# A change to a kernel

A Trainium2 kernel in Tile. Each change is traced through the code before it is run; then its result is given, and at the end why.

## The inputs

From the reference program:

~~~python
D_MODEL = 1024
BATCH = 1
SEQ = 512
DEPTH = 1
CTX_LEN = 256
GRID_W = 64
N_BRANCHES = 2
EPS = 1e-6
F32 = jnp.float32
DN_HEADS = 8
DN_DK = 128
DN_DV = 128
DN_CONV = 5
DN_CHUNK = 64
MLA_HEADS = 8
MLA_Q_RANK = 384
MLA_KV_RANK = 256
MLA_NOPE = 128
MLA_ROPE = 64
MLA_QK_DIM = MLA_NOPE + MLA_ROPE
MLA_V = 128
Q_BLOCK = 128
ROPE_BASE = 10000.0
N_EXPERTS = 16
EC_CAPACITY = 2
EXPERT_FF = 1408
DN_QKV_DIM = 2 * DN_HEADS * DN_DK + DN_HEADS * DN_DV
OFF_Z = DN_QKV_DIM
OFF_ALPHA = OFF_Z + DN_HEADS * DN_DV
OFF_BETA = OFF_ALPHA + 2 * DN_HEADS
OFF_CQ = OFF_BETA + 2 * DN_HEADS
OFF_CKV = OFF_CQ + MLA_Q_RANK
OFF_KROPE = OFF_CKV + MLA_KV_RANK
OFF_GATE = OFF_KROPE + MLA_ROPE
D_IN = OFF_GATE + N_BRANCHES * D_MODEL
IN_OFFSETS = (OFF_Z, OFF_ALPHA, OFF_BETA, OFF_CQ, OFF_CKV, OFF_KROPE, OFF_GATE)
kernel_name = "hybrid_deltanet_mla_ec_moe_dit_block"
_drawn_inputs = setup_inputs
def setup_inputs(seed: int = 0) -> dict:
    key = jax.random.key(seed)
    ks = jax.random.split(key, 26)
    d = D_MODEL
    nrm = lambda k, shape, scale: jax.random.normal(k, shape, F32) * scale
    gain = lambda k, n: 1.0 + 0.02 * jax.random.normal(k, (DEPTH, n), F32)
    dt = jnp.exp(jax.random.uniform(ks[10], (DEPTH, 2, DN_HEADS), F32, math.log(1e-3), math.log(1e-1)))
    return {
        'x': nrm(ks[0], (BATCH, SEQ, d), 1.0),
        'c': nrm(ks[1], (BATCH, d), 1.0),
        'ctx': nrm(ks[2], (BATCH, CTX_LEN, d), 1.0),
        'c_ctx': nrm(ks[3], (d,), 1.0),
        'ada_w': nrm(ks[4], (DEPTH, d, 6 * d), d ** -0.5),
        'ada_b': nrm(ks[5], (DEPTH, 6 * d), 0.02),
        'norm1_g': gain(ks[6], d),
        'norm2_g': gain(ks[7], d),
        'w_in': nrm(ks[8], (DEPTH, d, D_IN), d ** -0.5),
        'conv_w': nrm(ks[9], (DEPTH, DN_CONV, DN_QKV_DIM), DN_CONV ** -0.5),
        'a_log': jnp.log(jax.random.uniform(ks[11], (DEPTH, 2, DN_HEADS), F32, 1.0, 16.0)),
        'dt_bias': dt + jnp.log(-jnp.expm1(-dt)),
        'dn_norm_g': gain(ks[12], DN_DV),
        'w_out_a': nrm(ks[13], (DEPTH, DN_HEADS * DN_DV, d), (DN_HEADS * DN_DV) ** -0.5),
        'q_a_norm_g': gain(ks[14], MLA_Q_RANK),
        'w_uq': nrm(ks[15], (DEPTH, MLA_Q_RANK, MLA_HEADS * MLA_QK_DIM), MLA_Q_RANK ** -0.5),
        'kv_a_norm_g': gain(ks[16], MLA_KV_RANK),
        'w_ukv': nrm(ks[17], (DEPTH, MLA_KV_RANK, MLA_HEADS * (MLA_NOPE + MLA_V)), MLA_KV_RANK ** -0.5),
        'q_norm_g': gain(ks[18], MLA_QK_DIM),
        'k_norm_g': gain(ks[19], MLA_QK_DIM),
        'w_out_b': nrm(ks[20], (DEPTH, MLA_HEADS * MLA_V, d), (MLA_HEADS * MLA_V) ** -0.5),
        'w_o': nrm(ks[21], (DEPTH, d, d), d ** -0.5),
        'router_w': nrm(ks[22], (DEPTH, d, N_EXPERTS), d ** -0.5),
        'w_gate': nrm(ks[23], (DEPTH, N_EXPERTS, d, EXPERT_FF), d ** -0.5),
        'w_up': nrm(ks[24], (DEPTH, N_EXPERTS, d, EXPERT_FF), d ** -0.5),
        'w_down': nrm(ks[25], (DEPTH, N_EXPERTS, EXPERT_FF, d), EXPERT_FF ** -0.5),
    }
def setup_inputs(seed=0):
    import zlib
    import numpy as np
    out = dict(_drawn_inputs(seed))
    spreads = {}
    factors = {'norm1_g': 3.512,
     'norm2_g': 2.926,
     'dn_norm_g': 4.648,
     'q_a_norm_g': 8.0,
     'kv_a_norm_g': 8.0,
     'q_norm_g': 8.0,
     'k_norm_g': 8.0}
    for name, (base, spread) in spreads.items():
        noise = np.random.default_rng([zlib.crc32(name.encode()), seed]).standard_normal(out[name].shape)
        drawn = base * np.exp(spread * noise) if base else spread * noise
        out[name] = jnp.asarray(drawn.astype(out[name].dtype))
    for name, factor in factors.items():
        out[name] = (out[name] * factor).astype(out[name].dtype)
    return out
~~~

## The kernel

This version passes the check below. Parts that the changes do not touch are left out, as marked.

~~~python
import math
from contextlib import ExitStack
from itertools import chain
import numpy as np
import concourse.bass as bass
import concourse.tile as tile
from concourse import mybir
from concourse._compat import with_exitstack
F32 = mybir.dt.float32
F32R = mybir.dt.float32r
BF16 = mybir.dt.bfloat16
AF = mybir.ActivationFunctionType
OP = mybir.AluOpType
AX = mybir.AxisListType
PSUM = bass.MemoryType.PSUM
DRAM = bass.MemoryType.DRAM
P = 128
D = 1024
KT = 8
SEQ = 512
CTX = 256
TOK = SEQ + CTX
NH = 8
EPS = 1e-6
RANK_Q = 384
RANK_KV = 256
ROPE = 64
QKD = 192
NE = 16
CAP = 64
FF = 1408
C_Q, C_K, C_V, C_Z, C_AL, C_CQ, C_CKV, C_KR, C_GT = 0, 1024, 2048, 3072, 4096, 4128, 4512, 4768, 4832
PRM = dict(yh=2, ne=2, me=7, eb=5, xl=4, zr=3.5, ring=(3, 1, 2, 6, 7, 8, 0, 4, 5), d3=3, ma=1, s3=1, r3=1.5, p0=40, h0=41, jc=100, c1=5, c2=1, ql=7, ql2=1, xe='ddap', p2=1, pin=7, qb=1, sl=0, wb=2, da=3, rb=3, mf=0, wv=1, yl=14, ai=4, am=130, ph=112, pp=113, va=110, sc=120, ld=1.22, la=1.0, lm=1.44, cm=1.03, stop=0, seed=None, gc=(0, 0, 4, 16, 16), ch=3, hp=0, rk=20, rz=30, rc=40, rg=25, ra=45, aa=2, lat=1.0, zp=1, gpre=1, ahead=6, rgate=10)
STEP_F = [4, 5, 0, 1, 2, 3]
STEP_B = [5, 4, 3, 2, 1, 0]
_COLS = {}
# ... lines 37 to 39 left out
    parts = [
        ("ident", (p == f)),
        ("nh", np.full((P, 1), -0.5)),
        ("half", np.full((P, 1), 0.5)),
        ("ones", np.ones((P, P))),
        ("nsel16", -1.0 * (p % 32 == np.arange(NE)[None, :])),
# ... lines 46 to 69 left out
CONST = _const_array()
class _Job:
    def __init__(self, gen, after, lock):
        self.gen, self.after, self.need, self.guard = gen, list(after), lock, None
        self.done, self.ready, self.holds = False, 0.0, False
class _Emit:
    def __init__(self):
        self.jobs, self.clock, self.owner = [], 0.0, None
    def add(self, rank, gen, after=(), lock=False):
        j = _Job(gen, after, lock)
        j.rank = rank
        self.jobs.append(j)
        self.jobs.sort(key=lambda x: x.rank)
        return j
# ... lines 84 to 114 left out
    def until(self, *jobs):
        while any(not j.done for j in jobs):
            self.step()
def mm3(nc, out, wh, wl, xh, xl, first, last):
    nc.tensor.matmul(out, wh, xh, start=first, stop=False)
    nc.tensor.matmul(out, wh, xl, start=False, stop=False)
    nc.tensor.matmul(out, wl, xh, start=False, stop=last)
class _Pinned:
    def __init__(self, tc, engine):
        self._tc, self._e = tc, engine
    def __getattr__(self, name):
        f = getattr(self._e, name)
        return lambda *a, **kw: self._tc.keep_in_program_order(f(*a, **kw))
@with_exitstack
def hybrid_block(ctx: ExitStack, tc: tile.TileContext, I, out, dbg=None):
    nc = tc.nc
    dbg = dbg or {}
    def tap(name, ap):
        if name in dbg:
            nc.sync.dma_start(dbg[name], ap)
    def opened(**kw):
        cm = tc.tile_pool(bufs=1, **kw)
        return cm.__enter__(), lambda: cm.__exit__(None, None, None)
    def kept(**kw):
        return ctx.enter_context(tc.tile_pool(bufs=1, **kw))
    LATE = dict(reuse_waits="tile")
    NCST = _COLS["cos"][0]
    cp = kept(name="cp")
    ce, ce_close = opened(name="ce")
    sm_cm = tc.tile_pool(name="sm", bufs=2)
    sm = sm_cm.__enter__()
    dr = kept(name="dr", space=DRAM)
    st_cm = tc.tile_pool(name="st", bufs=2)
    st = st_cm.__enter__()
# ... lines 149 to 152 left out
    def pmm(shape, name):
        return ps.tile(shape, F32, tag="mm", name=name, bufs=2)
    flip = [0]
    def ptr(shape, name):
        flip[0] ^= 1
        return ps.tile(shape, F32, tag=f"t{flip[0]}", name=name)
    def pdn(shape, name):
        return psd.tile(shape, F32, tag="dn", name=name, bufs=4)
    CUT = [0, _COLS["half"][1], _COLS["iota"][1], NCST]
    csts = [pool.tile([P, b - a], F32, name=f"cst{i}") for i, (pool, a, b) in enumerate(zip((cp, cp, ce), CUT, CUT[1:]))]
    nc.sync.dma_start(csts[0], I["cst"][:, 0:CUT[1]])
    def K(n):
        a, b = _COLS[n]
        i = sum(a >= c for c in CUT[1:])
        return csts[i][:, a - CUT[i]:b - CUT[i]]
    ident = K("ident")
    ya_d = [dr.tile([2 * P, SEQ], F32, name=f"ya_d{p}") for p in range(4)]
    yb_d = [dr.tile([2 * P, SEQ], F32, name=f"yb_d{p}") for p in range(4)]
    ma_d = dr.tile([D, SEQ], F32, name="ma_d")
    cq_d = dr.tile([RANK_Q, SEQ], F32, name="cq_d")
    ckv_d = dr.tile([RANK_KV, TOK], F32, name="ckv_d")
    gt_d = dr.tile([2 * D, SEQ], F32, name="gt_d")
    mod_d = dr.tile([2, D], F32, name="mod_d")
    def rsqrt(out_ap, in_ap, scale):
        nc.gpsimd.tensor_scalar(out_ap, in_ap, scale, EPS, op0=OP.mult, op1=OP.add)
        nh = K("nh")
        for _ in range(len(out_ap.shape) - 2):
            nh = nh.unsqueeze(2)
        nc.gpsimd.tensor_tensor(out_ap, out_ap, nh.to_broadcast(list(out_ap.shape)), op=OP.pow)
    cl = ce.tile([P, KT, 32], F32, name="cl")
# ... lines 183 to 186 left out
    abw = gp.tile([P, KT, 96], F32, name="abw")
    alv = gp.tile([P, 2, 16], F32, name="alv")
    vw, vw_close = opened(name="vw")
    vr, vr_close = opened(name="vr")
    VR = vr.tile([P, 2, P], F32, name="VR")
    xn = []
    for t in range(6):
        xt = vw.tile([P, D], F32, name=f"xt{t}")
        src = I["x"][0, t * P:(t + 1) * P, :] if t < 4 else I["ctx"][0, (t - 4) * P:(t - 3) * P, :]
        nc.sync.dma_start(xt, src)
        xn.append(xt)
    row = 0
    VOFF = {}
# ... lines 200 to 210 left out
    ss0 = vr.tile([P, 6], F32, name="ss0")
    junk0 = st.tile([P, D], BF16, tag="whi", name="junk0")
    XT = vr.tile([P, KT, TOK], F32, name="XT")
    VT = cp.tile([P, row], F32, name="VT")
    CW = ce.tile([P, 120], F32, name="CW")
    V = lambda n: VT[:, VOFF[n][0]:VOFF[n][1]]
    CWv = CW.rearrange("p (t f) -> p t f", t=5)
    mods = {}
    def ada(q, raw_tile, banks, ahead):
        raws, pa = [], []
        def load(n):
            for k in range(len(raws), min(KT, n)):
                raw = raw_tile(f"aw{q}_{k}")
                nc.sync.dma_start(raw, I["ada_w"][0, k * P:(k + 1) * P, q * D:(q + 1) * D])
                raws.append(raw)
        for k0 in (0, 4):
# ... lines 227 to 241 left out
        r = cp.tile([P, KT, 2], F32, name=f"mod{q}")
        b0 = VOFF["ada_b"][0] + q * KT
        for k0 in (0, 4):
# ... lines 245 to 251 left out
        yield 0.9, 1, None if q in (2, 5) else "-"
        if q in (2, 5):
            pr = banks([KT, P], f"pr{q}")
            rc = ce.tile([P, KT], F32, name=f"rc{q}")
            nc.vector.tensor_copy(rc, r[:, :, 0])
            nc.tensor.transpose(pr, rc, ident)
            rr = ce.tile([KT, P], F32, name=f"rr{q}")
# ... lines 259 to 261 left out
    def load_split(src, kt, m, name, lo_eng=None, tiles=None):
        raw, wh, wl = tiles or (st.tile([P, kt, m], F32, tag="raw", name=f"raw_{name}", **RAW),
                                st.tile([P, kt, m], F32R, tag="whi", name=f"wh_{name}", **WB),
                                st.tile([P, kt, m], F32R, tag="wlo", name=f"wl_{name}", **WB))
        issued[name] = nc.sync.dma_start(raw, src).ins
        nc.scalar.activation(wh, raw, AF.Copy)
        (lo_eng or nc.gpsimd).tensor_sub(wl, raw, wh.bitcast(F32))
        return wh, wl
    em = _Emit()
    em.tc = tc
    NB = 4
    TE, SE, VE, GP = (_Pinned(tc, e) for e in (nc.tensor, nc.scalar, nc.vector, nc.gpsimd))
    HT = [hp.tile([P, 2, 2, 2, SEQ], F32R, tag=f"h{i}", name=f"ht{i}") for i in range(2)]
    HT = [HT[i // 2][:, i % 2] for i in range(NB)]
    HC = hq.tile([P, 3, 2, 2, CTX], F32R, tag="V", name="hc0")
    HC = [HC[:, i] for i in range(3)] + [hq.tile([P, 2, 2, CTX], F32R, tag="QN", name="hc1")]
    hx = lambda k, l: HT[k // 2][:, k % 2, l]
    hc = lambda k, l: HC[k // 2][:, k % 2, l]
    SEG = ((slice(0, 512), 0), (slice(512, TOK), 1))
    md = ce.tile([P, NB, 2, 2, 2], F32, name="md")
    gs1 = ce.tile([P, NB, 2, 2], F32, name="gs1")
    FIRST = (("k0", C_K), ("q0", C_Q), ("v0", C_V), ("k1", C_K + P))
    first = {}
    aq, raws = [], []
    def load_block(i):
        a = vr.tile([P, 2, KT, 2 * P], F32, tag="aq", name=f"aq{i}", bufs=3)
        for l in (1, 0):
            nc.sync.dma_start(a[:, l], I["ada_w"][0, :, l * D + i * 256:l * D + i * 256 + 256].rearrange("(k p) c -> p k c", p=P))
        aq.append(a)
    def load_first(j):
        nm, c0 = FIRST[j]
        raw = st.tile([P, KT, P], F32, tag="raw", name=f"raw_{nm}")
        nc.sync.dma_start(raw, w_in[:, :, c0:c0 + P])
        raws.append(raw)
    def split_first(j):
        nm, _ = FIRST[j]
        if j < 2:
            w = [st.tile([P, KT, P], F32R, tag=("whi", "wlo")[l], name=f"wf{j}{l}") for l in range(2)]
        else:
            w = [vw.tile([P, KT, P], F32R, tag=f"xt{2 * j - 2 + l}", name=f"wf{j}{l}") for l in range(2)]
        SE.activation(w[0], raws[j], AF.Copy)
        GP.tensor_sub(w[1], raws[j], w[0].bitcast(F32))
        first[nm] = (w, pdn([P, 512], f"pl_{nm}"))
    def vectors():
        pt = ptr([P, 2, P], "ptv")
        TE.transpose(pt[:, 0, :row], VR[:row, 0, :], ident[:row, :row])
        TE.transpose(pt[:, 1, :120], VR[:120, 1, :], ident[:120, :120])
        VE.tensor_copy(VT, pt[:, 0, :row])
        VE.tensor_copy(CW, pt[:, 1, :120])
        SE.activation(cl[:, :, 0:2].rearrange("p k m -> p m k"),
                      VT[:, 0:16].rearrange("p (m k) -> p m k", k=KT), AF.Silu)
    def norm(t):
        SE.activation(junk0, xn[t], AF.Square, accum_out=ss0[:, t:t + 1])
        rsqrt(ss0[:, t:t + 1], ss0[:, t:t + 1], 1.0 / D)
        VE.tensor_scalar(xn[t], xn[t], ss0[:, t:t + 1], None, op0=OP.mult)
    def tokens(k):
        pl = (pmm if k in (4, 5) else pdn)([P, 512], f"pl{k}")
        for t in range(4):
            TE.transpose(pl[:, t * P:(t + 1) * P], xn[t][:, k * P:(k + 1) * P], ident)
        if k < 4:
            VE.tensor_copy(XT[:, k, 0:512], pl)
        else:
            SE.activation(XT[:, k, 0:512], pl, AF.Copy)
    def tokens_ctx(k):
        pc = ptr([P, 256], f"pcx{k}")
        for t in range(2):
            TE.transpose(pc[:, t * P:(t + 1) * P], xn[4 + t][:, k * P:(k + 1) * P], ident)
        SE.activation(XT[:, k, 512:], pc, AF.Copy)
    def modulate(i):
        pa = pmm([P, 512], f"pa{i}")
        for l in (1, 0):
            for k0 in (0, 4):
                for g in range(4):
                    TE.matmul(pa[32 * g:32 * g + 32, l * 256:l * 256 + 256], cl[:, k0 + g, :],
                              aq[i][:, l, k0 + g], start=(k0 == 0), stop=(k0 == 4))
        m = vw.tile([P, 512], F32, tag="ms", name=f"ms{i}", bufs=2)
        SE.activation(m, pa, AF.Copy)
        yield
        pc = ptr([P, 4, P], f"pc{i}")
        for k in range(4):
            TE.transpose(pc[:, k], m[:, k * P:(k + 1) * P], ident)
        VE.tensor_reduce(md[:, i].rearrange("p l k j -> p (l k) j"),
                         pc.rearrange("p k (g j) -> p k j g", g=4)[:, :, 0:2], axis=AX.X, op=OP.add)
        b0 = VOFF["ada_b"][0]
        ab_ = VT[:, b0:b0 + 2 * KT].rearrange("p (l k) -> p l k", l=2)[:, :, 2 * i:2 * i + 2]
        VE.tensor_add(md[:, i], md[:, i], ab_.unsqueeze(3).to_broadcast([P, 2, 2, 2]))
        VE.scalar_tensor_tensor(gs1[:, i], md[:, i, 1], 1.0,
                                V("norm1_g")[:, 2 * i:2 * i + 2].unsqueeze(2).to_broadcast([P, 2, 2]),
                                op0=OP.add, op1=OP.mult)
        yield
        for sl, j in SEG:
            if j:
                yield
            for kk in range(2):
                k, h = 2 * i + kk, (HC if j else HT)[i][:, kk]
                if j == 0:
                    ys[kk] = vw.tile([P, TOK], F32, tag=f"xt{kk}", name=f"hm{k}")
                y = ys[kk]
                SE.activation(h[:, 0], XT[:, k, sl], AF.Identity, bias=md[:, i, 0, kk, j:j + 1],
                              scale=gs1[:, i, kk, j:j + 1])
                VE.tensor_scalar(y[:, sl], XT[:, k, sl], gs1[:, i, kk, j:j + 1], md[:, i, 0, kk, j:j + 1],
                                 op0=OP.mult, op1=OP.add)
                (GP if j else VE).tensor_sub(h[:, 1], y[:, sl], h[:, 0].bitcast(F32))
        yield
    ys = {}
    def begin(i, *names):
        for nm in names:
            w, pl = first[nm]
            for q, l in ((0, 0), (0, 1), (1, 0)):
                for k in (2 * i, 2 * i + 1):
                    TE.matmul(pl, w[q][:, k], hx(k, l), start=(k + q + l == 0), stop=(k == KT - 1 and q == 1))
    load_block(0)
    load_first(0)
    load_first(1)
    load_block(1)
    load_first(2)
    load_block(2)
    load_first(3)
    load_block(3)
    nc.sync.dma_start(abw[:, :, 0:32], w_in[:, :, C_AL:C_AL + 32])
    nc.sync.dma_start(abw[:, :, 32:96], w_in[:, :, C_KR:C_KR + 64])
    nc.sync.dma_start(alv[:, 0], I["a_log"].rearrange("o a b -> o (a b)").to_broadcast([P, 16]))
    nc.sync.dma_start(alv[:, 1], I["dt_bias"].rearrange("o a b -> o (a b)").to_broadcast([P, 16]))
    for i in (1, 2):
        nc.sync.dma_start(csts[i], I["cst"][:, CUT[i]:CUT[i + 1]])
    m = [modulate(i) for i in range(NB)]
    for t in range(4):
        norm(t)
    vectors()
    tokens(0)
    norm(4)
    tokens(1)
    norm(5)
    for k in range(2, KT):
        tokens(k)
    for k in range(2):
        tokens_ctx(k)
    next(m[0])
    split_first(0)
    next(m[0])
    next(m[0])
    split_first(1)
    split_first(2)
    next(m[1])
    next(m[1])
    begin(0, "k0", "q0")
    next(m[1])
    begin(0, "v0")
    begin(1, "k0", "q0", "v0")
    for k in range(2, KT):
        tokens_ctx(k)
    next(m[0])
    split_first(3)
    next(m[2])
    next(m[2])
    begin(0, "k1")
    next(m[2])
    next(m[1])
    begin(2, "k0", "q0")
    next(m[3])
    begin(2, "v0")
    next(m[3])
    begin(1, "k1")
    next(m[3])
    next(m[2])
    begin(2, "k1")
    begin(3, "k0", "q0", "v0", "k1")
    next(m[3])
    vr_close()
    abh = st.tile([P, KT, 96], F32R, tag="whi", name="abh")
    abl = st.tile([P, KT, 96], F32R, tag="wlo", name="abl")
# ... lines 433 to 441 left out
        pc = pmm([P, 256], f"pc_{name}") if ctx_ else None
# ... lines 443 to 455 left out
    ab = st.tile([P, 6, 96], F32, name="ab", bufs=1)
    beta = st.tile(G3, F32, name="beta", bufs=1)
    gg = st.tile(G3, F32, name="gg", bufs=1)
    eg = st.tile(G3, F32, name="eg", bufs=1)
    neg = st.tile(G3, F32, name="neg", bufs=1)
    aT = st.tile(G3, F32, name="aT", bufs=1)
    dss = st.tile(G3, F32, name="dss", bufs=1)
    def gates():
        pl, pc = yield from proj(0, 96, "ab", True, (abh, abl))
        abT = gp.tile([96, TOK], F32, name="abT")
# ... lines 466 to 474 left out
        xg = gp.tile(G3, F32, name="xg")
        e = gp.tile(G3, F32, name="e")
        u = gp.tile(G3, F32, name="u")
        lnu = gp.tile(G3, F32, name="lnu")
# ... lines 479 to 487 left out
        z0 = gp.tile(G3, F32, name="z0")
# ... lines 489 to 504 left out
        dsc = gp.tile(G3, F32, name="dsc")
# ... lines 506 to 519 left out
    junk = st.tile([P, QKD], BF16, name="junk", bufs=1)
    def conv(pl, pc, ft, y, name):
        n_ = TOK if pc is not None else SEQ
        x = cx.tile([P, TOK], F32, tag="cx", name=f"cx_{name}", bufs=3)
        w = lambda j: CWv[:, j, ft:ft + 1]
        segs = [(pl, 0, SEQ)] + ([(pc, SEQ, CTX)] if pc is not None else [])
        for src, o, n in segs:
            nc.scalar.activation(x[:, o:o + n], src, AF.Copy)
        for src, o, n in segs:
# ... lines 529 to 534 left out
    def to_tokens(y, nt, name):
        for t0 in range(0, nt, 4):
            n = min(4, nt - t0)
            p_ = ptr([P, 4, P], f"ptn_{name}{t0}")
            for t in range(n):
                nc.tensor.transpose(p_[:, t], y[:, (t0 + t) * P:(t0 + t + 1) * P], ident)
            yield p_, t0, n
    def power(out_ap, in_ap, which):
        c = K(which)
        for _ in range(len(out_ap.shape) - 2):
            c = c.unsqueeze(2)
        nc.gpsimd.tensor_tensor(out_ap, in_ap, c.to_broadcast(list(out_ap.shape)), op=OP.pow)
    QK, QV, Z = {}, {}, {}
    NK, SK, RQ = {}, {}, {}
    def pair_tiles(p):
        if p in QK:
            return
        pool = dp if p % 2 else dq
        QK[p] = pool.tile([P, 2, 2, TOK], F32, tag="qk", name=f"qk{p}")
        QV[p] = pool.tile([P, 2, SEQ + TOK], F32, tag="qv", name=f"qv{p}")
        NK[p] = sm.tile([P, 6, 2], F32, tag="nk", name=f"nk{p}")
        SK[p] = sm.tile([P, 6, 2], F32, tag="sk", name=f"sk{p}")
        RQ[p] = sm.tile([P, 4, 2], F32, tag="rq_", name=f"rq_{p}")
# ... lines 558 to 562 left out
        pl, pc = yield from proj(C_K + h * P, P, f"k{h}", True)
# ... lines 564 to 586 left out
    def head_v(h):
        p, a = divmod(h, 2)
        pair_tiles(p)
        y = cx.tile([P, TOK], F32, tag="cy", name=f"cy{h}", bufs=1)
        pl, pc = yield from proj(C_V + h * P, P, f"v{h}", True)
        conv(pl, pc, 16 + h, y, f"v{h}")
        yield 0, 8, "-"
        vt = QV[p][:, a, 512:].rearrange("p (t d) -> p t d", d=P)
        for p_, t0, m in to_tokens(y, 6, f"v{h}"):
            nc.vector.tensor_mul(vt[:, t0:t0 + m], p_[:, :m],
                                 SK[p][:, t0:t0 + m, a:a + 1].to_broadcast([P, m, P]))
        yield 0.7, 1, None
    def head_z(h):
        p, a = divmod(h, 2)
        Z[h] = dp.tile([P, SEQ], F32, tag="z", name=f"z{h}", bufs=2)
        pl, _ = yield from proj(C_Z + h * P, P, f"z{h}")
        nc.scalar.activation(Z[h], pl, AF.Silu)
        yield 0, 1, "-"
    def spill(c0, dst, i, nm, ctx_=False):
        pl, pc = yield from proj(c0 + i * P, P, f"{nm}{i}", ctx_)
        f = cx.tile([P, TOK], F32, tag="cx", name=f"f{nm}{i}", bufs=3) if ctx_ or not late else \
            late[0].tile([P, SEQ], F32, tag="f", name=f"f{nm}{i}", bufs=4)
        nc.scalar.activation(f[:, :SEQ], pl, AF.Copy)
        if ctx_:
            nc.scalar.activation(f[:, SEQ:], pc, AF.Copy)
        nc.sync.dma_start(dst[i * P:(i + 1) * P, :], f[:, :TOK if ctx_ else SEQ])
        yield 0, 1, "-"
    late, DN, held = [], {}, []
    def prepare(p):
        qk, qv = QK[p], QV[p]
        if p < 3:
            W = kv.tile([P, 24, P], F32, tag="V", name=f"W{p}")
            A = kv.tile([P, 16, P], F32, tag="A", name=f"A{p}")
            A = [A[:, 0:8], A[:, 8:16]]
        else:
            W = hq.tile([P, 24, P], F32, tag="V", name=f"W{p}")
            A = [hq.tile([P, 8, P], F32, tag="QN", name=f"A{p}0"),
                 late[0].tile([P, 8, P], F32, tag="A", name=f"A{p}1")]
# ... lines 625 to 628 left out
        ik = sm.tile([P, 6, 2], F32, tag="ik", name=f"ik{p}")
        bp = sm.tile([P, 6, 2, 2], F32, tag="bp", name=f"bp{p}")
        dsp = sm.tile([P, 6, 2], F32, tag="dsp", name=f"dsp{p}")
# ... lines 632 to 636 left out
        def decay(t):
            lat = t < 4
            GH = pdn([P, 4, P], f"GH{p}{t}")
# ... lines 640 to 644 left out
            Dm = kv.tile([P, 4, P], F32, tag="D", name=f"D{p}{t}", bufs=2)
# ... lines 646 to 654 left out
        def use(t, GH, Dm):
# ... lines 656 to 666 left out
            if lat:
                Dp = dp.tile([P, 2, P], F32, tag="Dp", name=f"Dp{p}{t}")
# ... lines 669 to 682 left out
    def inverse(p):
        W, A, bp, _ = DN[p]
        inv = dp.tile([P, 3, 32, 32], F32, tag="inv", name=f"inv{p}")
        E = kv.tile([P, 24, 64], F32, tag="E", name=f"E{p}")
# ... lines 687 to 694 left out
        for j in range(31):
            n = 31 - j
            tmp = dp.tile([P, 272], F32, tag="tmp", name=f"tmp{p}{j}", bufs=2)
# ... lines 698 to 703 left out
        VX = inv[:, 0].rearrange("p i m -> p (i m)").rearrange("p (m i) -> p m i", i=32)
        XR = inv[:, 1].rearrange("p i m -> p (i m)").rearrange("p (m i) -> p m i", i=32)
# ... lines 706 to 758 left out
        lo, hi = slice(0, 64), slice(64, 128)
        def first(m0):
            pY = pdn([P, 8, 64], f"pY2{p}{m0}")
            for m in range(m0, m0 + 8):
                dirn = (m // 2) % 2
                rhs = W[lo, m, lo] if dirn else E[lo, m, :]
                nc.tensor.matmul(pY[hi, m - m0], W[lo, m, hi], rhs, start=True, stop=True)
            nc.scalar.activation(Y2[hi, m0:m0 + 8], pY[hi], AF.Copy, scale=-1.0)
# ... lines 767 to 789 left out
        if p == 3:
            A1 = dp.tile([P, 8, P], F32, tag="inv", name="A31")
# ... lines 792 to 794 left out
    def scan(p, zjobs):
# ... lines 796 to 801 left out
        O = dp.tile([P, 4, 2, P], F32, tag="O", name=f"O{p}")
        S = [None, None]
        T = lambda tag, nm, bufs=2: dp.tile([P, 2, P], F32, tag=tag, name=nm, bufs=bufs)
# ... lines 805 to 875 left out
        r = sm.tile([P, 4, 2], F32, name=f"ro{p}", tag="ro")
# ... lines 877 to 885 left out
        while not all(j.done for j in zjobs):
# ... lines 887 to 896 left out
    def add_heads(p, after=()):
        A_jobs[p] = []
        for h in (2 * p, 2 * p + 1):
            for f in (head_k, head_q, head_v):
                j = em.add(PRM['rk'] + p, f(h), after=list(after) + seq[-PRM['ch']:len(seq) - PRM['ch'] + 1], lock=True)
                seq.append(j)
                A_jobs[p].append(j)
# ... lines 904 to 910 left out
    ones_b = cp.tile([P, 2, P], BF16, name="ones_b")
# ... lines 912 to 916 left out
    def raw4(n):
        rot[0] += 1
        return st.tile([P, D], F32, tag=("raw", "whi", "wlo")[rot[0] % 3], name=n)
# ... lines 920 to 932 left out
    def add_ada(qs, rank, after):
        for q in qs:
            aj.append(em.add(rank, ada(q, raw4, pmm, PRM['ahead']), after=after + aj[-1:], lock=True))
            aj[-1].guard = lambda: held
# ... lines 937 to 948 left out
    cqs = ml.tile([P, 3, 2, SEQ], F32R, name="cqs")
    ckvs = ml.tile([P, 2, 2, TOK], F32R, name="ckvs")
    trig = kv.tile([P, 2, 4, ROPE], F32, tag="D", name="trig", bufs=2)
    vecs = kv.tile([P, 4 * P], F32, tag="D", name="vecs", bufs=2)
    gq, gk, mq, rkv, sspe, rkv2 = (vecs[:, a:b] for a, b in zip((0, 192, 384, 388, 394, 400), (192, 384, 388, 394, 400, 406)))
    ke = kv.tile([P, 2048], F32, tag="A", name="ke")
# ... lines 955 to 957 left out
    def rope(eng, x, tmp, rep, outs):
        s5 = sinT.rearrange("p t (a b f) -> p t a b f", a=2, b=2)
        x6 = x.rearrange("p t h (a b f) -> p t h a b f", a=2, b=2)
        t6 = tmp.rearrange("p t h (a b f) -> p t h a b f", a=2, b=2)
        for b in range(2):
            for a_ in range(2):
                eng.tensor_mul(t6[:, :, :, a_, b], x6[:, :, :, a_, 1 - b],
                               s5[:, :, a_, b].unsqueeze(2).to_broadcast([P, 4, rep, 16]))
        eng.tensor_mul(x, x, cosT.unsqueeze(2).to_broadcast([P, 4, rep, ROPE]))
        for o in outs:
            eng.tensor_add(o, x, tmp)
    w_uq = I["w_uq"][0].rearrange("(k p) c -> p k c", p=P)
    w_ukv = I["w_ukv"][0].rearrange("(k p) c -> p k c", p=P)
    WQ, WKV = {}, {}
    def load_wq(p):
        WQ[p] = early[0] if p == 1 else (at if p % 2 else ml).tile([P, 2, 3, 384], F32R, tag="u", name=f"wq{p}")
        for k0, n in ((0, 2), (2, 1)):
            raw = st.tile([P, n, 384], F32, tag="raw", name=f"wqr{p}{k0}")
            nc.sync.dma_start(raw, w_uq[:, k0:k0 + n, p * 384:(p + 1) * 384])
            nc.scalar.activation(WQ[p][:, 0, k0:k0 + n], raw, AF.Copy)
            nc.gpsimd.tensor_sub(WQ[p][:, 1, k0:k0 + n], raw, WQ[p][:, 0, k0:k0 + n].bitcast(F32))
    def load_wkv(p):
        WKV[p] = load_split(w_ukv[:, :, p * 512:(p + 1) * 512], 2, 512, f"ukv{p}")
        held.append(p)
    def compressed():
        rawq = ml.tile([P, 2304], F32, tag="u", name="crawq")[:, 0:1536].rearrange("p (k t) -> p k t", k=3)
        rawk = kv.tile([P, 2, TOK], F32, tag="E", name="crawk")
        sq = ke[:, 0:1536]
        U = kv.tile([P, 24, P], F32, tag="V", name="U_").rearrange("p a t -> p (a t)")
# ... lines 987 to 1000 left out
        for nm, raw, sq, n, nt, dst, gn, sums in (("q", rawq, sq.rearrange("p (k t) -> p k t", k=3), 3, 4, cqs, "q_a_norm_g", mq),
# ... lines 1002 to 1023 left out
            yield 0.6, 0.5 if nm == "q" else 2.5, None
    def split_evac(src, hi, lo):
        nc.scalar.activation(hi, src, AF.Copy)
        nc.vector.tensor_sub(lo, src, hi.bitcast(F32))
    hold = []
    QN_, KN_, VT_, RK_, U_, RQN = {}, {}, {}, {}, {}, {}
    HD, PM = {}, {}
    def prep_q(p):
# ... lines 1032 to 1034 left out
        W_ = WQ[p]
        qn = qno if p % 2 else kv.tile([P, 4, 2, QKD], F32, tag="E", name=f"qn{p}")
        rq = sm.tile([P, 2, 4, 2], F32, tag="rq", name=f"rq{p}")
# ... lines 1038 to 1051 left out
        U = pool.tile([P, 2304], F32, tag="u", name=f"U{p}")
# ... lines 1053 to 1058 left out
    def prep_kv(p):
# ... lines 1060 to 1063 left out
        Vt = (hq if p % 2 else kv).tile([P, 6, 2, 2, P], F32R, tag="V", name=f"V{p}")
        rk = sm.tile([P, 6, 2], F32, tag="rk", name=f"rk{p}")
# ... lines 1066 to 1085 left out
        rkn = sm.tile([P, 6, 2], F32, tag="rkn", name=f"rkn{p}")
# ... lines 1087 to 1091 left out
    def prep_head(h):
# ... lines 1093 to 1096 left out
        if not HD:
            hold.append(hp.tile([P, 4096], F32R, tag="h0", name="kq"))
        kq = hold[0]
        QN = (at if h % 2 else hq).tile([P, 2, SEQ], F32R, tag="QN", name=f"QN{h}")
        QA = kq[:, 3072 + h % 2 * 512:3584 + h % 2 * 512]
        if h % 2:
            KN = at.tile([P, 2, TOK], F32R, tag="KN", name=f"KN{h}")
            KA = at.tile([P, TOK], F32R, tag="KA", name=f"KA{h}")
            KL = at.tile([64, TOK], F32R, tag="KL", name=f"KL{h}")
        else:
            KN, KA, KL = kq[:, 0:1536].rearrange("p (l t) -> p l t", l=2), kq[:, 1536:2304], kq[0:64, 2304:3072]
# ... lines 1108 to 1135 left out
    def scores(h):
        QN, QA, KN, KA, KL = HD[h]
        Pm = early[1][h] if h < 2 else at.tile([P, 4, TOK], F32, tag="Pm", name=f"Pm{h}", bufs=2)
        for t in range(4):
            q_ = slice(t * P, (t + 1) * P)
            mx = sm.tile([P, 4], F32, tag="mx", name=f"mx{h}{t}", bufs=4)
            s_ = pss.tile([P, 2, 512], F32, tag="S", name=f"pS{h}{t}", bufs=2)
# ... lines 1143 to 1159 left out
    def values(h):
        p, a = divmod(h, 2)
        Pm, Vt = PM[h], VT_[p]
        po = ps.tile([P, SEQ], F32, tag="t1", name=f"po{h}")
        prev = None
        for kt_ in range(7):
            if kt_ < 6:
                p_ = ps.tile([P, SEQ], F32, tag="t0", name=f"pPT{h}{kt_}")
                for t in range(4):
                    nc.tensor.transpose(p_[:, t * P:(t + 1) * P], Pm[:, t, kt_ * P:(kt_ + 1) * P], ident)
                PT = at.tile([P, 2, SEQ], F32R, tag="PT", name=f"PT{h}{kt_}", bufs=2) if h or kt_ > 1 else early[2][kt_]
# ... lines 1171 to 1183 left out
    def add_pair(p):
        prev = [jh[2 * p - 3]] if p > 1 else [jc]
        jq[p] = em.add(PRM['pp'] if p else PRM['p0'], prep_q(p), after=prev)
        jkv[p] = em.add(PRM['pp'] if p else PRM['p0'], prep_kv(p), after=prev + ([jv[2 * p - 3]] if p > 1 else []))
    def add_prep(h):
        p = h // 2
        jh[h] = em.add(PRM['ph'] if h else PRM['h0'], prep_head(h), after=[jq[p], jkv[p]] + ([js[h - 2]] if h > 1 else []) +
                       ([jh[h - 1]] if h % 2 else []), lock=True)
    def add_att(h):
        js[h] = em.add(PRM['sc'], scores(h), after=[jh[h]] + ([js[h - 1]] if h else []) + ([jv[h - 2]] if h > 1 else []))
        jv[h] = em.add(PRM['va'], values(h), after=[js[h]] + ([jv[h - 1]] if h else []))
    add_pair(0)
    em.until(*zj[3])
    odd = hp.tile([P, 4096], F32, tag="h1", name="odd")
# ... lines 1198 to 1204 left out
    at, at_close = opened(name="at", **LATE)
    early = [at.tile([P, 2, 3, 384], F32R, tag="u", name="wq1"),
             [at.tile([P, 4, TOK], F32, tag="Pm", name=f"Pm{h}", bufs=2) for h in range(2)],
             [at.tile([P, 2, SEQ], F32R, tag="PT", name=f"PT0{k}", bufs=2) for k in range(2)]]
# ... lines 1209 to 1224 left out
    def load_y(tiles, src, nm):
        for k in range(4):
            raw = st.tile([P, 2, SEQ], F32, tag="raw", name=f"yraw{nm}{k}", **RAW)
            nc.sync.dma_start(raw, src[k].rearrange("(k p) t -> p k t", p=P))
            y = tiles[k]
            nc.scalar.activation(y[:, :, 0], raw, AF.Copy)
            (nc.gpsimd if k % 2 or nm == "b" else nc.vector).tensor_sub(y[:, :, 1], raw, y[:, :, 0].bitcast(F32))
            yield 0, PRM["yl"] if nm == "b" else 1, None
    def gates_of(i, nm, dt):
        if i:
            gm = room[0].tile([P, 3, SEQ], F32, tag=("yo", "hd")[dt // PRM["yh"] % 2], name=f"gr{nm}{dt}", bufs=2)
            gr = gm[:, 0]
        else:
            if not gra:
                gra.append(hq.tile([P, 2, SEQ], F32, tag="QN", name="gra"))
# ... lines 1240 to 1247 left out
    QB = (nc.scalar, nc.sync, nc.gpsimd)[PRM["qb"]]
# ... lines 1249 to 1257 left out
        pa = pmm([P, SEQ], f"pm{nm}{dt}")
# ... lines 1259 to 1264 left out
    def out_a(Y):
        for dt in range(KT):
            if dt >= PRM["eb"] and room and len(early_b) < PRM['ne']:
                early_b.append(gates_of(1, "b", len(early_b)))
            gr, _ = gates_of(0, "a", dt)
            pa = yield from branch(0, "a", Y, dt, gr)
            nc.vector.tensor_mul(gr, pa, gr)
            nc.sync.dma_start(ma_d[dt * P:(dt + 1) * P, :], gr)
            yield 0, 0, None
    Ya = [ya.tile([P, 2, 2, SEQ], F32R, name=f"Ya{k}") for k in range(4)]
# ... lines 1275 to 1288 left out
    st_cm = tc.tile_pool(name="st3", bufs=2, **LATE)
    st = st_cm.__enter__()
    RAW["bufs"] = PRM["rb"]
    WB["bufs"] = PRM["wb"]
    Yb = [b.tile([P, 4, 2, SEQ], F32R, tag="big", name=f"Yb{i}") for i, b in enumerate((big, bg1))]
# ... lines 1294 to 1299 left out
    xm = [xp.tile([P, D], F32, name=f"xm{t}") for t in range(4)]
    m5 = xp.tile([P, 512], F32, name="m5")
    mo, mo_close = opened(name="mo", side="right", **LATE)
    MG = mo.tile([P, KT, 2, SEQ], F32R, name="MG")
    mod2 = mo.tile([P, D], F32, name="mod2")
    gr_p, gr_close = opened(name="grq", side="right", **LATE)
    rw = gr_p.tile([P, KT, NE], F32, name="rw")
    rwz = gr_p.tile([P, KT, 32], F32, name="rwz")
    rb = gr_p.tile([P, NE, KT], F32, name="rb")
    rs = gr_p.tile([P, NE], F32, name="rs")
    def late_loads():
        nc.scalar.dma_start(mod2, mod_d[0:1, :].to_broadcast([P, D]))
        for t in range(4):
            nc.scalar.dma_start(xm[t], I["x"][0, t * P:(t + 1) * P, :])
        for h in range(2):
            nc.scalar.dma_start(m5[64 * h:64 * h + 64], mod_d[1:2, h * 512:(h + 1) * 512].to_broadcast([64, 512]))
# ... lines 1316 to 1329 left out
    def load_wo(n, W_):
        for k in range(0, KT, 2):
            raw = st.tile([P, 2, 512], F32, tag="raw", name=f"woraw{n}{k}", **RAW)
            issued[f"woraw{n}{k}"] = nc.sync.dma_start(raw, I["w_o"][0, k * P:(k + 2) * P, n * 512:(n + 1) * 512].rearrange("(k p) t -> p k t", p=P)).ins
            if PRM['mf']:
                nc.gpsimd.tensor_mul(raw, raw, mod2[:, n * 512:(n + 1) * 512].unsqueeze(1).to_broadcast([P, 2, 512]))
            w2 = W_[k // 2]
            nc.scalar.activation(w2[:, :, 0], raw, AF.Copy)
            (nc.gpsimd if k % 4 else nc.vector).tensor_sub(w2[:, :, 1], raw, w2[:, :, 0].bitcast(F32))
            yield 0, 3, None
    WO0 = wx.tile([P, KT, 2, 512], F32R, tag="wx", name="WO0")
    WO = {0: [WO0[:, 2 * k:2 * k + 2] for k in range(4)]}
# ... lines 1342 to 1344 left out
    WO1 = [b.tile([P, 4, 2, 512], F32R, tag="big", name=f"WO1{i}") for i, b in enumerate((big, bg1))]
# ... lines 1346 to 1348 left out
    gs2 = xp.tile([P, KT], F32, name="gs2")
# ... lines 1350 to 1358 left out
    lb = xp.tile([P, NE], F32, name="lb")
    nc.vector.tensor_copy(lb, plb)
    nc.vector.tensor_mul(rwz[:, :, 0:NE], rw, gs2.unsqueeze(2).to_broadcast([P, KT, NE]))
    r2 = xp.tile([P, 5], F32, name="r2")
    m8 = xp.tile([NE, 8], F32, name="m8")
    m1 = xp.tile([P, 4], F32, name="m1")
    s1 = xp.tile([P, 4], F32, name="s1")
    nlg = xp.tile([P, 4, NE], F32, name="nlg")
    aff = xp.tile([P, 4, NE], F32, name="aff")
    slot = xp.tile([P, 4, NE], F32, name="slot")
    psr, psr_close = opened(name="psr", space=PSUM, **LATE)
    pa = psr.tile([NE, SEQ], F32, name="paT")
    cand = ex.tile([NE, CAP + 2 * P], F32, tag="og", name="cand")
    ident_b = xp.tile([NE, NE], BF16, name="ident_b")
    nc.vector.tensor_copy(ident_b, ident[:NE, :NE])
    def top(src, work, dst):
        for r in range(CAP // 8):
            best = dst[:, 8 * r:8 * r + 8] if dst is not None else m8
            nc.vector.max(best, src)
            if r < CAP // 8 - 1:
                nc.vector.match_replace(work, best, src, -1.0)
            src = work
    for n in range(2):
        if n:
            X2 = wx.tile([P, 4, 2, D], F32R, tag="wx", name="X2")
        for t in range(4):
            for c0, w in ((0, 256), (256, 256)) if n and t == 3 else ((0, 512),):
# ... lines 1386 to 1393 left out
                else:
                    tm = gr_p.tile([P, 512], F32, tag="gr", name=f"tm{n}{t}{c0}", bufs=2)
# ... lines 1396 to 1399 left out
            xT = gr_p.tile([P, KT, P], F32, tag="xT", name=f"xT{t}", bufs=2)
            x_ = gr_p.tile([P, D], F32, tag="x2", name=f"x2{t}")
# ... lines 1402 to 1418 left out
            zq = gr_p.tile([P, P], F32, tag="zq", name=f"zq{t}", bufs=2)
# ... lines 1420 to 1436 left out
            elif PRM["xe"][t] == "p":
                xn = gr_p.tile([P, D], F32, tag="x2", name=f"xn{t}")
                nc.gpsimd.tensor_scalar(xn, xm[t], r2[:, ts_], None, op0=OP.mult)
                nc.gpsimd.tensor_sub(X2[:, t, 1], xn, X2[:, t, 0].bitcast(F32))
            elif PRM["xe"][t] == "a":
                xn = gr_p.tile([P, D], F32, tag="x2", name=f"xn{t}")
# ... lines 1443 to 1456 left out
    GE = 4
    GW = GE * CAP
    XE = big.tile([P, 2, KT, GW], F32, tag="big", name="XE")
    OH = rp.tile([P, 4, GE, CAP], F32R, name="OH")
# ... lines 1461 to 1463 left out
    ge = ex.tile([NE, 2, SEQ], BF16, tag="og", name="ge")
# ... lines 1465 to 1470 left out
    mk = xp.tile([P, 2, 4, NE], BF16, name="mk")
# ... lines 1472 to 1484 left out
    ps3 = ctx.enter_context(tc.tile_pool(name="ps3", bufs=1, space=PSUM, reuse_waits="tile"))
    pe = lambda shape, tag, name, bufs=2: ps3.tile(shape, F32, tag=tag, name=name, bufs=bufs)
# ... lines 1487 to 1491 left out
        for k0 in (0, 2, 4, 6) if g else (2, 0, 4, 6):
# ... lines 1493 to 1505 left out
    ring0 = {k: k[0].tile([P, 3072], F32, tag=k[1], name=f"ring_{k[1]}") for k in ring}
    ring = [ring[i] for i in PRM["ring"]]
    npc = [0]
    def piece(m, name):
        slot_ = ring[npc[0] % len(ring)]
        npc[0] += 1
        w = ring0.pop(slot_, None)
        if w is None:
            w = slot_[0].tile([P, 3072], F32, tag=slot_[1], name=name)
        return w.rearrange("p (k f) -> p k f", k=3) if m == D else w[:, :2 * FF].rearrange("p (k f) -> p k f", k=2)
    halves = {}
    for k, tag in ((0, "hd"), (1, "hd"), (6, "yo"), (7, "yo")):
        halves[k] = ex.tile([P, FF], F32, tag=tag, name=f"w_gate0_{k}", bufs=2)
# ... lines 1519 to 1521 left out
    FA = 768
    ga = chain.from_iterable(gather(g) for g in range(4))
    GSTEP = {(0, "w_gate", 2): 2, (0, "w_gate", 4): 2}
    GSTEP.update({(e, "w_gate", k0): 1 for e in (1, 2, 4, 5, 8, 9) for k0 in (0, 4)})
    CH = ((0, 320), (320, 448))
    ys_ = []
    for e in range(NE):
        pg = [pe([P, 448], "g", f"pg{e}{c}") for c in range(2)]
        pu = [pe([P, 448], "u", f"pu{e}{c}") for c in range(2)]
        for nm, dst in (("w_gate", pg), ("w_up", pu)):
# ... lines 1532 to 1550 left out
        og = ex.tile([P, 4, 2, CAP], F32, tag="og", name=f"og{e}")
# ... lines 1552 to 1557 left out
        yo = ex.tile([P, 3, 512], F32R, tag="yo", name=f"yo{e}", bufs=2)
        oT = yo[:, 2].rearrange("p (t s) -> p t s", t=4)
        nc.vector.tensor_scalar(oT, p_, 0.0, None, op0=OP.is_gt)
        gs = ex.tile([P, 1], F32, tag="gs", name=f"gs{e}", bufs=2)
        nc.vector.reduce_sum(gs, p_.rearrange("p t s -> p (t s)"), axis=AX.X)
        hh = ex.tile([P, 2, FA], F32, tag="hd", name=f"hd{e}", bufs=2)
# ... lines 1564 to 1612 left out
_INS = ["x", "c", "ctx", "c_ctx", "ada_w", "ada_b", "norm1_g", "norm2_g", "w_in", "conv_w", "a_log", "dt_bias",
        "dn_norm_g", "w_out_a", "q_a_norm_g", "w_uq", "kv_a_norm_g", "w_ukv", "q_norm_g", "k_norm_g", "w_out_b",
        "w_o", "router_w", "w_gate", "w_up", "w_down"]
def kernel(**inputs):
# ... lines 1617 to 1622 left out
    for n, a in given.items():
        arrays[f"in_{n}_dram"] = a
        aps[n] = nc.dram_tensor(f"in_{n}_dram", a.shape, mybir.dt.from_np(a.dtype), kind="ExternalInput").ap()
    out = nc.dram_tensor("out_0_dram", (1, SEQ, D), F32, kind="ExternalOutput").ap()
# ... lines 1627 to 1631 left out
~~~

## The check

Each version is built for the chip and then run in the instruction-level simulator with its race detector on. The run must end, and the outputs must be finite and agree with the reference within bounds. A version can fail by a data race, a semaphore race, a deadlock, NaN or inf, wrong values, a read of memory that it has not written, or a refusal by the build. The simulator fills memory that was never written with NaN and refuses most reads of bytes that still belong to an earlier tile. Tile gives a tile its slot at its first write; tiles of one tag take their slots in the order in which the code first writes them, while other ready work may be reordered; a deadlock over slots is found when the kernel is built. The race detector takes semaphore waits and drains, with what follows from them, as order. Queue order serves between TensorE's matmuls and transposes, except in the row-tile case below; on another engine it does not order a compute instruction's write after an earlier compute instruction's read, whatever the distance. It also counts as data races, when nothing orders them, two engines on one PSUM bank and 32-partition quadrant, reads included; two matmuls from different row tiles of one tiling mode into one bank and quadrant; and two Pool instructions in which different Q7 cores both read or both write the same 16 partitions, the cores being counted from each operand's start partition. A wait on an engine's compute instruction covers its earlier compute instructions. Most reads of SBUF or PSUM bytes last written under another tensor's name are refused, padding included.

## Change 1, to the kernel above

~~~diff
--- before.py
+++ after.py
@@ -190,10 +190,9 @@
     vr, vr_close = opened(name="vr")
     VR = vr.tile([P, 2, P], F32, name="VR")
     xn = []
-    for t in range(6):
+    for t in range(4):
         xt = vw.tile([P, D], F32, name=f"xt{t}")
-        src = I["x"][0, t * P:(t + 1) * P, :] if t < 4 else I["ctx"][0, (t - 4) * P:(t - 3) * P, :]
-        nc.sync.dma_start(xt, src)
+        nc.sync.dma_start(xt, I["x"][0, t * P:(t + 1) * P, :])
         xn.append(xt)
     row = 0
     VOFF = {}
@@ -283,25 +282,32 @@
     FIRST = (("k0", C_K), ("q0", C_Q), ("v0", C_V), ("k1", C_K + P))
     first = {}
     aq, raws = [], []
-    def load_block(i):
-        a = vr.tile([P, 2, KT, 2 * P], F32, tag="aq", name=f"aq{i}", bufs=3)
-        for l in (1, 0):
-            nc.sync.dma_start(a[:, l], I["ada_w"][0, :, l * D + i * 256:l * D + i * 256 + 256].rearrange("(k p) c -> p k c", p=P))
-        aq.append(a)
+    def load_block(i, parts=(1, 0)):
+        if len(aq) == i:
+            aq.append(vr.tile([P, 2, KT, 2 * P], F32, tag="aq", name=f"aq{i}", bufs=3))
+        for l in parts:
+            nc.sync.dma_start(aq[i][:, l], I["ada_w"][0, :, l * D + i * 256:l * D + i * 256 + 256].rearrange("(k p) c -> p k c", p=P))
+    def load_ctx():
+        a = vr.tile([P, 2, KT, 2 * P], F32, tag="aq", name="xctx", bufs=3).rearrange("p l k c -> p (l k c)")
+        for t in range(2):
+            xn.append(a[:, t * D:(t + 1) * D])
+            nc.sync.dma_start(xn[4 + t], I["ctx"][0, t * P:(t + 1) * P, :])
     def load_first(j):
         nm, c0 = FIRST[j]
         raw = st.tile([P, KT, P], F32, tag="raw", name=f"raw_{nm}")
         nc.sync.dma_start(raw, w_in[:, :, c0:c0 + P])
         raws.append(raw)
-    def split_first(j):
+    def split_hi(j):
         nm, _ = FIRST[j]
         if j < 2:
             w = [st.tile([P, KT, P], F32R, tag=("whi", "wlo")[l], name=f"wf{j}{l}") for l in range(2)]
         else:
             w = [vw.tile([P, KT, P], F32R, tag=f"xt{2 * j - 2 + l}", name=f"wf{j}{l}") for l in range(2)]
         SE.activation(w[0], raws[j], AF.Copy)
-        GP.tensor_sub(w[1], raws[j], w[0].bitcast(F32))
-        first[nm] = (w, pdn([P, 512], f"pl_{nm}"))
+        first[nm] = [w, None]
+    def split_lo(j):
+        w = first[FIRST[j][0]][0]
+        VE.tensor_sub(w[1], raws[j], w[0].bitcast(F32))
     def vectors():
         pt = ptr([P, 2, P], "ptv")
         TE.transpose(pt[:, 0, :row], VR[:row, 0, :], ident[:row, :row])
@@ -327,19 +333,19 @@
         for t in range(2):
             TE.transpose(pc[:, t * P:(t + 1) * P], xn[4 + t][:, k * P:(k + 1) * P], ident)
         SE.activation(XT[:, k, 512:], pc, AF.Copy)
-    def modulate(i):
+    def ada_block(i):
         pa = pmm([P, 512], f"pa{i}")
         for l in (1, 0):
             for k0 in (0, 4):
                 for g in range(4):
                     TE.matmul(pa[32 * g:32 * g + 32, l * 256:l * 256 + 256], cl[:, k0 + g, :],
                               aq[i][:, l, k0 + g], start=(k0 == 0), stop=(k0 == 4))
-        m = vw.tile([P, 512], F32, tag="ms", name=f"ms{i}", bufs=2)
-        SE.activation(m, pa, AF.Copy)
-        yield
+        ms[i] = vw.tile([P, 512], F32, tag="ms", name=f"ms{i}", bufs=2)
+        SE.activation(ms[i], pa, AF.Copy)
+    def columns(i):
         pc = ptr([P, 4, P], f"pc{i}")
         for k in range(4):
-            TE.transpose(pc[:, k], m[:, k * P:(k + 1) * P], ident)
+            TE.transpose(pc[:, k], ms[i][:, k * P:(k + 1) * P], ident)
         VE.tensor_reduce(md[:, i].rearrange("p l k j -> p (l k) j"),
                          pc.rearrange("p k (g j) -> p k j g", g=4)[:, :, 0:2], axis=AX.X, op=OP.add)
         b0 = VOFF["ada_b"][0]
@@ -348,85 +354,88 @@
         VE.scalar_tensor_tensor(gs1[:, i], md[:, i, 1], 1.0,
                                 V("norm1_g")[:, 2 * i:2 * i + 2].unsqueeze(2).to_broadcast([P, 2, 2]),
                                 op0=OP.add, op1=OP.mult)
-        yield
-        for sl, j in SEG:
-            if j:
-                yield
-            for kk in range(2):
-                k, h = 2 * i + kk, (HC if j else HT)[i][:, kk]
-                if j == 0:
-                    ys[kk] = vw.tile([P, TOK], F32, tag=f"xt{kk}", name=f"hm{k}")
-                y = ys[kk]
-                SE.activation(h[:, 0], XT[:, k, sl], AF.Identity, bias=md[:, i, 0, kk, j:j + 1],
-                              scale=gs1[:, i, kk, j:j + 1])
-                VE.tensor_scalar(y[:, sl], XT[:, k, sl], gs1[:, i, kk, j:j + 1], md[:, i, 0, kk, j:j + 1],
-                                 op0=OP.mult, op1=OP.add)
-                (GP if j else VE).tensor_sub(h[:, 1], y[:, sl], h[:, 0].bitcast(F32))
-        yield
-    ys = {}
+    def modulate(i, j):
+        sl = SEG[j][0]
+        for kk in range(2):
+            k, h = 2 * i + kk, (HC if j else HT)[i][:, kk]
+            y = vw.tile([P, SEQ], F32, tag=f"xt{kk}", name=f"hm{k}{j}")[:, :sl.stop - sl.start]
+            SE.activation(h[:, 0], XT[:, k, sl], AF.Identity, bias=md[:, i, 0, kk, j:j + 1],
+                          scale=gs1[:, i, kk, j:j + 1])
+            VE.tensor_scalar(y, XT[:, k, sl], gs1[:, i, kk, j:j + 1], md[:, i, 0, kk, j:j + 1],
+                             op0=OP.mult, op1=OP.add)
+            VE.tensor_sub(h[:, 1], y, h[:, 0].bitcast(F32))
+    ms = {}
     def begin(i, *names):
         for nm in names:
+            if i == 0:
+                first[nm][1] = pdn([P, 512], f"pl_{nm}")
             w, pl = first[nm]
             for q, l in ((0, 0), (0, 1), (1, 0)):
                 for k in (2 * i, 2 * i + 1):
                     TE.matmul(pl, w[q][:, k], hx(k, l), start=(k + q + l == 0), stop=(k == KT - 1 and q == 1))
-    load_block(0)
+    load_block(0, (1,))
     load_first(0)
+    load_block(0, (0,))
     load_first(1)
     load_block(1)
     load_first(2)
     load_block(2)
+    load_block(3)
     load_first(3)
-    load_block(3)
+    load_ctx()
     nc.sync.dma_start(abw[:, :, 0:32], w_in[:, :, C_AL:C_AL + 32])
     nc.sync.dma_start(abw[:, :, 32:96], w_in[:, :, C_KR:C_KR + 64])
     nc.sync.dma_start(alv[:, 0], I["a_log"].rearrange("o a b -> o (a b)").to_broadcast([P, 16]))
     nc.sync.dma_start(alv[:, 1], I["dt_bias"].rearrange("o a b -> o (a b)").to_broadcast([P, 16]))
     for i in (1, 2):
         nc.sync.dma_start(csts[i], I["cst"][:, CUT[i]:CUT[i + 1]])
-    m = [modulate(i) for i in range(NB)]
     for t in range(4):
         norm(t)
     vectors()
-    tokens(0)
+    for k in range(4):
+        tokens(k)
+    split_hi(0)
+    split_lo(0)
+    for k in range(4, KT):
+        tokens(k)
+    ada_block(0)
+    split_hi(1)
+    columns(0)
+    modulate(0, 0)
+    split_lo(1)
+    begin(0, "k0", "q0")
+    ada_block(1)
+    split_hi(2)
+    columns(1)
+    modulate(1, 0)
+    begin(1, "k0", "q0")
+    ada_block(2)
+    split_lo(2)
+    begin(0, "v0")
+    columns(2)
+    modulate(2, 0)
+    begin(1, "v0")
+    ada_block(3)
+    begin(2, "k0")
+    columns(3)
+    modulate(3, 0)
+    begin(2, "q0", "v0")
+    split_hi(3)
+    split_lo(3)
+    begin(3, "k0")
     norm(4)
-    tokens(1)
     norm(5)
-    for k in range(2, KT):
-        tokens(k)
-    for k in range(2):
+    begin(3, "q0", "v0")
+    for k in range(4):
         tokens_ctx(k)
-    next(m[0])
-    split_first(0)
-    next(m[0])
-    next(m[0])
-    split_first(1)
-    split_first(2)
-    next(m[1])
-    next(m[1])
-    begin(0, "k0", "q0")
-    next(m[1])
-    begin(0, "v0")
-    begin(1, "k0", "q0", "v0")
-    for k in range(2, KT):
+    begin(0, "k1")
+    begin(1, "k1")
+    for k in range(4, KT):
         tokens_ctx(k)
-    next(m[0])
-    split_first(3)
-    next(m[2])
-    next(m[2])
-    begin(0, "k1")
-    next(m[2])
-    next(m[1])
-    begin(2, "k0", "q0")
-    next(m[3])
-    begin(2, "v0")
-    next(m[3])
-    begin(1, "k1")
-    next(m[3])
-    next(m[2])
+    for i in range(NB):
+        modulate(i, 1)
     begin(2, "k1")
-    begin(3, "k0", "q0", "v0", "k1")
-    next(m[3])
+    begin(3, "k1")
     vr_close()
     abh = st.tile([P, KT, 96], F32R, tag="whi", name="abh")
     abl = st.tile([P, KT, 96], F32R, tag="wlo", name="abl")
~~~

### Trace

1. The diff, in order.
 - The `xn` loop now loads four x tiles, `xt0..xt3`; ctx is no longer loaded there.
 - `load_block` takes `parts`, and the `aq` tile (vr, tag "aq", bufs=3, 16 KiB per partition) is made on the first call for `i`.
 - `load_ctx` is new: a fifth "aq" tile `xctx`, whose flattened halves become `xn[4]` and `xn[5]`.
 - `split_first` becomes `split_hi` (ScalarE, tags "whi"/"wlo" of `st`, or xt2..xt5) and `split_lo`, moved from Pool to VectorE.
 - The `modulate` generator becomes `ada_block` (tag "mm", "ms"), `columns` (tags t0/t1) and `modulate(i, j)` with `hm` tiles of [P, SEQ].
 - `begin` takes its "dn" tile when i is 0.
 - The call sequence is rewritten: the loads are reordered, `norm(4)` and `norm(5)` move almost to the end, and the ctx halves come last.

2. The xn loop. `xt4` and `xt5` are no longer made by the loop, while `split_hi(3)` still makes tiles of tags `xt4`, `xt5` (2*3-2+l = 4, 5), [P, 8, 128] F32R, 4 KiB each. The same tags hold the same bytes as before. `xn` has four entries until `load_ctx` appends two; `norm(4)` and `tokens_ctx` are traced after it, so the Python index exists. Closed.

3. `load_ctx` shapes. [P, 2, 8, 256] flattens to 4096 columns; `a[:, 0:1024]` and `a[:, 1024:2048]` are each [P, 1024] and are written whole by DMA before `norm(4)`. The upper 2048 columns are never read. `VE.tensor_scalar(xn[t], xn[t], ...)` stays in bounds. Closed.

4. Do the "aq" slots cycle? First writes: aq0, aq1, aq2 take the three slots; aq3 needs aq0 released, that is, the TensorE reads of `ada_block(0)`; xctx needs aq1 released, the reads of `ada_block(1)`. On the sync queue everything after `load_block(3)` waits with it: `load_first(3)`, `load_ctx`, abw, alv, csts 1 and 2. `ada_block(0)` reads aq0 and `cl`, which `vectors()` writes from `VR`; the VR loads are in left-out lines before these loads. `ada_block(0)` needs nothing behind `load_block(3)`. By itself this is no cycle. The order xctx after `ada_block(1)` is kept for step 7.

5. The "raw" slots, bufs=2: raw_k0, raw_q0, raw_v0, raw_k1. raw_v0 needs raw_k0's readers `split_hi(0)` and `split_lo(0)`. Their inputs are raw_k0 alone, already loaded, and both stand before `ada_block(0)`. raw_k1 needs `split_hi(1)` and `split_lo(1)`; those sit before `ada_block(1)`. This works provided that `split_hi(1)` can write its output.

6. The "whi" slots. `st` is opened with `bufs=2`, and the members in this stretch are:
 - `junk0 = st.tile([P, D], BF16, tag="whi", name="junk0")`, first written by `norm(0)` through `SE.activation(junk0, xn[t], AF.Square, ...)`;
 - `wf00`, first written by `split_hi(0)`;
 - `wf10`, first written by `split_hi(1)`.
 The third one needs a slot from one of the first two. "wlo" holds only wf01 and wf11 here, two slots, no wait. When does a "whi" slot come free? `junk0` is one tile for every `norm(t)`, so its accessors are norm(0) to norm(5), and its release depends on all of them. `wf00` is read by `begin(0..3, "k0")`, and later still by the `proj` of `head_k(0)`.

7. Which comes first, by hand:
 - norm(0..3): junk0 takes slot 0.
 - `split_hi(0)`: wf00 takes slot 1.
 - `ada_block(0)` then `split_hi(1)`: wf10 needs slot 0 or slot 1.
 - Slot 0 opens only after the `norm(5)` Square. That is a `SE` instruction, and `SE` is `_Pinned`, which wraps each call in `keep_in_program_order`; norm(5) is traced after split_hi(1), on the same engine. So split_hi(1) waits for norm(5), and norm(5) stands behind split_hi(1).
 - Slot 1 opens only after `begin(3, "k0")`, which reads `hx(6, l)` written by `SE.activation` in `modulate(3, 0)`, also behind split_hi(1) on the pinned engine.
 Could the scheduler hoist norm(5) anyway? It reads xctx, whose DMA needs aq1 released by `ada_block(1)`. That block is traced after `begin(0, "k0", "q0")` on pinned `TE`, and that `begin` reads `first["q0"]`, i.e. wf10. The data path closes the same ring without the ScalarE order.

8. Did the old order avoid it? There norm(4) and norm(5) ran before the first `split_first(0)`, with ctx in xt4/xt5 from the start, so junk0 was finished before wf10 asked for its slot. The diff moves the last uses of junk0 past wf10's first write and leaves the junk0 line alone. The cycle is therefore new.

9. The PSUM "dn" tag, bufs=4. tokens(0..3, 6, 7) take six tiles, each released by its evacuation; then pl_k0, pl_q0, pl_v0 and pl_k1 are created on `begin(0, ...)`. Those are four live tiles in four slots, and all `tokens` evacuations precede them. "mm": tokens 4 and 5, then pa0..pa3, each evacuated by `SE.activation(ms[i], pa, ...)`. Closed.

10. `hm` tiles: tags xt0/xt1, [P, 512] sliced to 512 or 256 columns. xn[0] and xn[1] are last read by tokens(7), traced before `modulate(0, 0)`. `wf2` on xt2/xt3 follows tokens(7) as well. `ms2` needs ms0, whose last reader is `columns(0)`, earlier. These slots turn over.

11. New operands. `VE.tensor_sub(w[1], raws[j], w[0].bitcast(F32))` is an SBUF op on VectorE, legal. `modulate(i, 1)` reads `XT[:, k, 512:]`, written by all eight `tokens_ctx` calls before it; only `k1`'s `begin(2)` and `begin(3)` follow, and they read the latent halves. `begin` starts with start=True at k=0, q=0, l=0 for each name, and stops at k=7, q=1, so the accumulation flags are unchanged. Nothing here fails earlier.

12. Weighing. Space does not grow: the hm tiles shrink and xctx shares a tag. The one fault found is the slot ring junk0 → wf10 → (pinned ScalarE order, and wf10 → begin → ada_block(1) → xctx) → norm(5) → junk0. It is present on every schedule, since both slots of "whi" are held by tiles whose last accessors stand behind the waiter. Slot assignment happens at build, so it should be met before any simulated value. The forecast is a deadlock over the "whi" slots, found when the kernel is built.

Verdict before the run: it deadlocks (chance of passing: 4 in 100).

### Result

The version deadlocked.

~~~text
DeadlockException: Deadlock detected!
Tile wf10_263 (needed by I-265, InstActivation from kernel.py::127) is waiting for a slot of tag 'whi' of pool 'st' (bufs=2); all of that tag's slots are held by junk0_131, wf00_216.
Tile raw_k1_159 (needed by I-160, InstDMACopy from kernel.py::298) is waiting for a slot of tag 'raw' of pool 'st' (bufs=2); all of that tag's slots are held by raw_q0_146, raw_v0_151.
Tile xctx_161 (needed by I-162, InstDMACopy from kernel.py::294) is waiting for a slot of tag 'aq' of pool 'vr' (bufs=3); all of that tag's slots are held by aq1_148, aq2_153, aq3_156.
If the tiles on a line above must be live at the same time, raise bufs= for their tag or give some of them another tag.
  line 1636, in kernel: with tile.TileContext(nc) as tc:
~~~

## Trying a fix

Step 7 of the trace found this fault: wf10_263 waits on tag 'whi' (bufs=2), whose slots are held by junk0_131 and wf00_216. The lines for raw_k1_159 and xctx_161 follow from it. A repair must end junk0's life at norm(3), without adding space.

~~~diff
--- before.py
+++ after.py
@@ -293,4 +293,5 @@
             xn.append(a[:, t * D:(t + 1) * D])
             nc.sync.dma_start(xn[4 + t], I["ctx"][0, t * P:(t + 1) * P, :])
+        xn.append(a[:, 2 * D:3 * D])
     def load_first(j):
         nm, c0 = FIRST[j]
@@ -318,5 +319,5 @@
                       VT[:, 0:16].rearrange("p (m k) -> p m k", k=KT), AF.Silu)
     def norm(t):
-        SE.activation(junk0, xn[t], AF.Square, accum_out=ss0[:, t:t + 1])
+        SE.activation(junk0 if t < 4 else xn[6], xn[t], AF.Square, accum_out=ss0[:, t:t + 1])
         rsqrt(ss0[:, t:t + 1], ss0[:, t:t + 1], 1.0 / D)
         VE.tensor_scalar(xn[t], xn[t], ss0[:, t:t + 1], None, op0=OP.mult)
~~~

The squares of norm(4) and norm(5) go to columns 2048 to 3071 of xctx, which nothing else uses, so junk0 is released after norm(3) and wf10 takes its slot. split_lo(1) then frees raw_q0 and ada_block(1) frees aq1. No pool grows, and the scratch may be F32 since only accum_out is read. What remains is a second ring through left-out lines, or a race in the new order that the deadlock hid; neither shows in the printed code. Chance of passing: 85 in 100.

The patched version passed the check.

The run confirms that the "whi" ring is gone and that no second fault showed in the simulator; the patched version was not run on a chip. The patch cures the fault, keeps the late ctx loads and adds no space. "A repair must end junk0's life at norm(3)" is too strong: giving `junk0` a tag of its own would also free the slot, though no run tested that.

## Why change 1 failed

The rule that decides the case is that a slot opens only after its tile's last access, and one tile written by six calls is live until the last of them. The message, which names both holders, fits it. In the kernel before the change, all six `norm` calls preceded `split_first(0)`, so `junk0` was finished before a third tile asked for "whi".

On a chip. The build stops while the instructions are being ordered, so no program exists and nothing reaches a chip.

The trace in hindsight. The forecast was right. Steps 6 and 7 decided it, and the patched version, which changes only where the squares of `norm(4)` and `norm(5)` are written, bears them out.

Step 7 has one false detail: "reads `hx(6, l)` written by `SE.activation`". Only l=0 is; l=1 is written by `VE.tensor_sub(h[:, 1], ...)`. The ring stands through l=0. Step 1's "flattened halves" is also false: `xn[4]` and `xn[5]` are the first two quarters of the 4096 flattened columns, as step 3 has it.

Step 4's "everything after `load_block(3)` waits with it" is unproved, since `nc.sync` is not wrapped in `_Pinned` and ready work may be reordered. Nothing rested on it. Step 4 placed the `VR` loads in left-out lines only by inference.

The first result shows that step 5's proviso on raw_k1 was not met. The pass shows that steps 9 to 11 hid no second fault that the check sees.

To carry over. When calls that share one scratch tile are moved later, list every tile of that scratch's tag and compare the scratch's new last use with the first write of the tile that needs its slot. A ring closes where a pinned order or a data path puts that last use behind that write and no other slot of the tag can come free first. Include tiles whose tag serves an unrelated purpose, as `junk0` does in "whi".
